# A change to a kernel

A Trainium2 kernel in raw Bass. Each change is traced through the code before it is run; then its result is given, and at the end why.

## The inputs

From the reference program:

~~~python
D_MODEL = 1024
BATCH = 1
SEQ = 512
DEPTH = 1
DIFF_HEADS = 4
DIFF_HD = 64
DIFF_VD = 2 * DIFF_HD
DIFF_W = DIFF_HEADS * DIFF_VD
NSA_HEADS = 8
NSA_KV = 2
NSA_GQ = NSA_HEADS // NSA_KV
NSA_HD = 64
NSA_W = NSA_HEADS * NSA_HD
MIX_W = DIFF_W + NSA_W
CMP_LEN = 32
CMP_STRIDE = 16
CMP_HIDDEN = 256
SLC_BLOCK = 64
SLC_TOPK = 16
WINDOW = 512
Q_BLOCK = 128
SLC_Q_CHUNK = 64
N_BUCKETS = 32
MAX_DISTANCE = 128
N_BIAS_HEADS = DIFF_HEADS + NSA_HEADS
D_FF = -(-8 * D_MODEL // (3 * 256)) * 256
NSA_KV_W = NSA_KV * NSA_HD
N_IN = 3 * DIFF_HEADS * 2 * DIFF_HD + NSA_W + 6 * NSA_KV_W + 3 * NSA_HEADS
NEG = -1e30
EPS = 1e-6
kernel_name = "hymba_diff_nsa_block"
_drawn_inputs = setup_inputs
def setup_inputs(seed: int = 0) -> dict:
    key = jax.random.key(seed)
    ks = jax.random.split(key, 24)
    f32 = jnp.float32
    nrm = lambda k, shape, s: (jax.random.normal(k, shape, f32) * s)
    gain = lambda k, shape: 1.0 + 0.05 * jax.random.normal(k, shape, f32)
    L = DEPTH
    return {
        "x": jax.random.normal(ks[0], (BATCH, SEQ, D_MODEL), f32),
        "norm1": gain(ks[1], (L, D_MODEL)),
        "w_in": nrm(ks[2], (L, D_MODEL, N_IN), D_MODEL ** -0.5),
        "lambda_q1": nrm(ks[3], (L, DIFF_HD), 0.1),
        "lambda_k1": nrm(ks[4], (L, DIFF_HD), 0.1),
        "lambda_q2": nrm(ks[5], (L, DIFF_HD), 0.1),
        "lambda_k2": nrm(ks[6], (L, DIFF_HD), 0.1),
        "diff_subln": gain(ks[7], (L, DIFF_VD)),
        "cmp_pos_k": nrm(ks[8], (L, CMP_LEN, NSA_HD), 0.5),
        "cmp_w1_k": nrm(ks[9], (L, CMP_LEN * NSA_HD, CMP_HIDDEN), (CMP_LEN * NSA_HD) ** -0.5),
        "cmp_w2_k": nrm(ks[10], (L, CMP_HIDDEN, NSA_HD), CMP_HIDDEN ** -0.5),
        "cmp_pos_v": nrm(ks[11], (L, CMP_LEN, NSA_HD), 0.5),
        "cmp_w1_v": nrm(ks[12], (L, CMP_LEN * NSA_HD, CMP_HIDDEN), (CMP_LEN * NSA_HD) ** -0.5),
        "cmp_w2_v": nrm(ks[13], (L, CMP_HIDDEN, NSA_HD), CMP_HIDDEN ** -0.5),
        "nsa_norm": gain(ks[14], (L, NSA_W)),
        "w_out": nrm(ks[15], (L, MIX_W, D_MODEL), MIX_W ** -0.5),
        "norm2": gain(ks[16], (L, D_MODEL)),
        "w_gate": nrm(ks[17], (L, D_MODEL, D_FF), D_MODEL ** -0.5),
        "w_up": nrm(ks[18], (L, D_MODEL, D_FF), D_MODEL ** -0.5),
        "w_down": nrm(ks[19], (L, D_FF, D_MODEL), D_FF ** -0.5),
        "rel_bias": nrm(ks[20], (N_BUCKETS, N_BIAS_HEADS), 0.5),
        "final_norm": gain(ks[21], (D_MODEL,)),
    }
def setup_inputs(seed=0):
    import zlib
    import numpy as np
    out = dict(_drawn_inputs(seed))
    spreads = {}
    factors = {'lambda_q1': 4.361, 'lambda_k1': 3.167, 'lambda_q2': 8.0}
    for name, (base, spread) in spreads.items():
        noise = np.random.default_rng([zlib.crc32(name.encode()), seed]).standard_normal(out[name].shape)
        drawn = base * np.exp(spread * noise) if base else spread * noise
        out[name] = __import__('jax').numpy.asarray(drawn.astype(out[name].dtype))
    for name, factor in factors.items():
        out[name] = (out[name] * factor).astype(out[name].dtype)
    return out
~~~

## The kernel

This version passes the check below. Parts that the changes do not touch are left out, as marked.

~~~python
import math
from contextlib import ExitStack
import numpy as np
import concourse.bass as bass
from concourse import mybir
F32 = mybir.dt.float32
F32R = mybir.dt.float32r
ALU = mybir.AluOpType
ACT = mybir.ActivationFunctionType
AX = mybir.AxisListType
P = 128
D = 1024
T = 512
NT = T // P
KT = D // P
DIFF_HEADS, HD = 4, 64
NSA_HEADS, GROUPS = 8, 2
HEADS_PER_GROUP = NSA_HEADS // GROUPS
NHEADS = DIFF_HEADS + NSA_HEADS
N_BUCKETS, MAX_DISTANCE = 32, 128
CMP_LEN, CMP_STRIDE, CMP_HIDDEN = 32, 16, 256
N_CMP = (T - CMP_LEN) // CMP_STRIDE + 1
NC = 32
# ... lines 24 to 28 left out
NEG = 1e30
# ... lines 30 to 39 left out
E_SLOTS = 4
# ... lines 41 to 45 left out
def shape_constants():
# ... lines 47 to 59 left out
    n = np.arange(NC)[None, :]
    hidden = (n * CMP_STRIDE + CMP_LEN - 1 > q) | (n >= N_CMP)
    cmask = np.where(hidden, np.float32(NEG), np.float32(0)).reshape(NT, P, NC).transpose(1, 0, 2)
    has = (np.arange(T) >= CMP_LEN - 1).astype(np.float32).reshape(NT, P).T
    return {"c_ident": ident, "c_choice": choice, "c_causal": np.ascontiguousarray(causal),
            "c_cmask": np.ascontiguousarray(cmask), "c_has": np.ascontiguousarray(has)}
# ... lines 66 to 70 left out
            ("og", (1, 3)), ("og", (1, 1)), ("og", (1, 0)), ("mt", 2), ("mt", 3), ("od", (0, 0)), ("od", (0, 1)), ("od", (0, 2)),
            ("od", (0, 3)), ("od", (1, 0)), ("od", (1, 1)), ("od", (1, 2)), ("od", (1, 3))]
BASE_JOBS = 4
EARLY_DIFF = 2
# ... lines 75 to 81 stand in the diff
    BEGIN += [(j, kt, 0) for j in range(2) if kt < 8] + [(j, kt - 2, 1) for j in range(2)]
PIECES = {"ht": 1, "hc": 1, "mt": 1, "og": 4, "od": 4}
ACT_UNITS = {"q": 2, "dq": 2, "k": 2, "dk": 2, "mt": 1}
DVE_UNITS = {"q": 2, "dq": 2, "k": 2, "dk": 2, "c": 2}
A11, S1, S2, A12, S3, S4, A22 = range(7)
T1, T3, T2, T4 = range(4)
PRODUCTS = [(A11, ("w", 0, 0), 0), (S3, ("sum", T3), 1), (S1, ("sum", T1), 0), (S2, ("sum", T2), 2),
            (A12, ("w", 1, 0), 0), (S4, ("w", 1, 1), 1), (A22, ("sum", T4), 0)]
# ... lines 90 to 118 left out
        for to, begin, add in SUMS:
            todo += [("mixed", to, (b,), begin, add) for b in blocks]
    for to, begin, add in OF_DOWN:
# ... lines 122 to 128 left out
    for kind, a in PROJ_JOBS:
        if kind == "h":
            chunks += [("w1", (a, q)) for q in range(4)]
        elif kind not in ("ht", "hc", "mt"):
# ... lines 133 to 141 left out
def plan_slots():
    slots = []
    groups = [(h, b) for h in range(2, NSA_HEADS) for b in range(2)]
    pairs = [(h, i) for h in range(DIFF_HEADS) for i in range(NT)]
    def nsa(h, b):
        slots.extend(("nsa", h, b, i) for i in range(NT))
    def diff(n):
# ... lines 149 to 162 left out
def hymba_block(nc, x, norm1, w_in, lambda_q1, lambda_k1, lambda_q2, lambda_k2, diff_subln,
# ... lines 164 to 168 left out
    slots = plan_slots()
# ... lines 170 to 184 left out
        kind, a = jobs[j]
# ... lines 186 to 191 left out
        if kind in ("og", "od"):
# ... lines 193 to 200 left out
        elif jobs[j][0] not in ("ht", "hc", "mt"):
# ... lines 202 to 204 left out
    def wanted(slot):
        kind, h, b, _ = slot
# ... lines 207 to 253 left out
    blk_hi_in, blk_lo_in = ([[] for _ in range(n_steps + 6)] for _ in range(2))
# ... lines 255 to 259 left out
    turned = [s for s in range(n_slots) if not (slots[s][0] == "diff" and slots[s][2] == 0)]
    turn = {s: n for n, s in enumerate(turned)}
    last_group = [s for s in range(last_nsa - NT + 1, last_nsa + 1)]
    units = []
    for s in turned:
        if slots[s][0] != "nsa" or s in last_group:
            units.append((s,))
        elif slots[s][3] == NT - 1:
            units.append(tuple(range(s - NT + 1, s + 1)))
    unit_at = {u[-1]: n for n, u in enumerate(units)}
# ... lines 270 to 278 stand in the diff
            return 0, 6 * P, 2 * P
        if kind == "diff":
            return (0, 0, (i + 1) * P) if s > last_nsa and i % 2 == 0 else (1, 0, (i + 1) * P)
        if i == NT - 1:
# ... lines 283 to 285 left out
    def held_by(s):
        which, lo, n = place_of_probs(s)
        mine = [unit_of[x_] for x_ in range(s) if x_ in turn and place_of_probs(x_)[0] == which
                and place_of_probs(x_)[1] < lo + n and lo < sum(place_of_probs(x_)[1:])]
        return max(mine, default=None)
    turns_upto = [sum(1 for x_ in turned if x_ <= s) for s in range(n_slots)]
    def last_in_slot(s):
        return s - E_SLOTS if s - E_SLOTS in turn else s - E_SLOTS + 1
    def bias_head(slot):
        return slot[1] if slot[0] == "diff" else DIFF_HEADS + slot[1]
    bias_order = []
    for s in slots:
        if s[0] != "cmp" and bias_head(s) not in bias_order:
            bias_order.append(bias_head(s))
    bias_first = {h: min(i for i, s in enumerate(slots) if s[0] != "cmp" and bias_head(s) == h) for h in bias_order}
    bias_last = {h: max(i for i, s in enumerate(slots) if s[0] != "cmp" and bias_head(s) == h) for h in bias_order}
# ... lines 302 to 305 left out
    hi_before = [sum(his.get(jobs[i][0], 0) for i in range(j)) for j in range(n_jobs)]
    with ExitStack() as ctx:
        def sem(name):
            return ctx.enter_context(nc.semaphore(name))
# ... lines 310 to 316 stand in the diff
        cols = sb("cols", [P, 56])
        relb = sb("relb", [N_BUCKETS, NHEADS])
        cmask = sb("cmask", [P, NT, NC])
        has_cmp = sb("has_cmp", [P, NT])
        lam = sb("lam", [P, 8])
        w2 = sb("w2", [P, 2, 2, HD])
        stat = sb("stat", [P, 64])
# ... lines 324 to 329 left out
        cstat = sb("cstat", [P, NT, 4, NSA_HEADS])
# ... lines 331 to 349 left out
        with ExitStack() as attention:
            mix = sb("mix", [P, NT, D], F32, attention)
            with ExitStack() as mixed:
                mixT = sb("mixT", [P, 2 * KT, T], F32R, mixed)
            q_nsa = sb("q_nsa", [P, NSA_HEADS, T], F32R, attention)
# ... lines 355 to 358 left out
            E = sb("E", [P, E_SLOTS, 512], F32, attention)
            PT = sb("PT", [P, 1024], F32, attention)
            kc_s = sb("kc_s", [P, 2, GROUPS, NC], F32R, attention)
# ... lines 362 to 413 left out
        s_qk, s_add, s_exp, s_comb = sem("s_qk"), sem("s_add"), sem("s_exp"), sem("s_comb")
        s_turn, s_pt, s_pv, s_of, s_odf = sem("s_turn"), sem("s_pt"), sem("s_pv"), sem("s_of"), sem("s_odf")
# ... lines 416 to 431 left out
        NORM_BANK = ps[2]
# ... lines 433 to 457 left out
        NORMED = [(2, 1), (3, 1), (0, 0), (1, 0), (0, 1), (1, 1), (2, 0), (3, 0)]
# ... lines 459 to 463 left out
        def taken(eng, n):
            if n == 0 or n in RUNNING:
                eng.wait_ge(s_run, 2 * ((0,) + RUNNING).index(n) + 2)
            else:
                eng.wait_ge(s_resid, max(i + 1 for i, x_ in enumerate(adds) if x_[0] == n))
# ... lines 469 to 490 left out
        def sum_part(i, what):
            kind, _, at_, _, _ = todo[i]
# ... lines 493 to 534 left out
            d = (k - down0) % (RAW_SLOTS + MORE_SLOTS)
            return d if k >= down0 and d >= RAW_SLOTS else ((down0 + d) if k >= down0 else k) % RAW_SLOTS
        def raw_at(k):
            n = slot_of(k)
# ... lines 539 to 545 stand in the diff
        def od_bank(dh, t):
            return ps[2 + 4 * dh + t] if 4 * dh + t < 6 else PROJ[t % 2]
        turned_x = [(kt, (ps[2], ps[3], ps[4], ps[5], ps[2], ps[3], ps[4], ps[5])[kt]) for kt in range(KT)]
        block = ctx.enter_context(nc.Block())
        @block.sync
        def _(sp):
            for t in range(NT):
                sp.dma_start(xres[:, t, :], x[0, t * P:(t + 1) * P, :]).then_inc(s_x[t], 16)
            def spread_bias(n):
# ... lines 555 to 557 left out
                sp.dma_start(bias_rows[h, :, :], bias_scratch[h:h + 1, :].to_broadcast([P, 384])).then_inc(s_spread[n % 3], 16)
            for k in range(len(chunks)):
# ... lines 560 to 587 left out
                else:
# ... lines 589 to 592 left out
                    sp.dma_start(dst[:, 0:chunk_cols(k)].rearrange("p (k n) -> p k n", k=src.shape[1]), src).then_inc(signal, 16)
                if k == KEYS_DONE:
                    sp.wait_ge(s_dup[3], 32)
                for i in [i for i in range(len(copy_at)) if copy_at[i] == k]:
                    _, to, _, begin, _ = todo[i]
                    if i >= 4:
                        sp.wait_ge(s_copied[i % 4], 16 * (i // 4))
                    sp.dma_start(sum_part(i, ("sum", to)), sum_part(i, ("w",) + begin)).then_inc(s_copied[i % 4], 16)
# ... lines 601 to 627 left out
        def _(pool):
# ... lines 629 to 646 left out
            def add_sum(i):
                kind, to, at_, begin, add = todo[i]
# ... lines 649 to 683 left out
        def _(pe):
# ... lines 685 to 688 left out
            def turn_residual(i):
                kt, bank = turned_x[i]
                for t in range(NT):
                    mm = nc.tensor.transpose(bank[:, t * P:(t + 1) * P], xres[:, t, kt * P:(kt + 1) * P], ident[:, :])
                mm.then_inc(s_tp, 1)
# ... lines 694 to 696 left out
            def columns(bank, k, kt):
                hi, lo = wv_hi(k)[:, kt * P:(kt + 1) * P], wv_lo(k)[:, kt * P:(kt + 1) * P]
# ... lines 699 to 701 left out
            def columns_low_last(bank, k, kt):
                hi, lo = wv_hi(k)[:, kt * P:(kt + 1) * P], wv_lo(k)[:, kt * P:(kt + 1) * P]
# ... lines 704 to 708 left out
            def proj_piece(j, piece):
# ... lines 710 to 717 left out
                if kind in ("og", "od"):
# ... lines 719 to 725 left out
                    mm = three(bank[:, :], mix_hi(f)[:, t * P:(t + 1) * P], mix_lo(f)[:, t * P:(t + 1) * P],
                               wv_hi(kw)[:, c:c + 512], wv_lo(kw)[:, c:c + 512], piece == 0, piece == 3)
                elif kind == "mt":
                    if a >= 4:
                        pe.wait_ge(s_of, of_upto[unit_of[last_nsa if a == 7 else cmp_last]])
                    else:
                        pe.wait_ge(s_scaled, a + 1)
                    for t in range(NT):
                        mm = nc.tensor.transpose(bank[:, t * P:(t + 1) * P], mix[:, t, a * P:(a + 1) * P], ident[:, :])
                elif kind in ("vg", "dv"):
# ... lines 736 to 740 left out
                    for kt in range(2 * (piece % 4), 2 * (piece % 4) + 2):
                        kw = chunks_of(j)[kt // 4]
                        c = (kt % 4) * n
                        mm = three(o, xT_hi[:, kt, t * P:(t + 1) * P], xT_lo[:, kt, t * P:(t + 1) * P],
                                   wv_hi(kw)[:, c:c + n], wv_lo(kw)[:, c:c + n], kt == 0, kt == KT - 1)
                elif kind == "h":
# ... lines 747 to 751 left out
                    for jj in range(2):
# ... lines 753 to 756 left out
                        mm = nc.tensor.matmul(o, both, wv_lo(kw)[:, c:c + CMP_HIDDEN], start=False,
                                              stop=piece == 7 and jj == 1)
                    if piece % 2 == 1 and piece < 7:
                        mm.then_inc(s_w1, 1)
                elif kind == "ht":
                    pe.wait_ge(s_gelu, 1)
                    for kv in range(2):
                        for m in range(2):
                            c = (2 * kv + m) * GROUPS * NC
                            mm = nc.tensor.transpose(bank[:, c:c + GROUPS * NC], hid_rows[:, 2 * kv + m, :],
                                                     ident[0:GROUPS * NC, 0:GROUPS * NC])
                elif kind == "hc":
                    pe.wait_ge(s_small, 16 * 4)
                    pe.wait_ge(s_evac, job_of[("ht", 0)] + 1)
                    for m in range(2):
                        nc.tensor.matmul(bank[0:HD, 0:GROUPS * NC], w2[:, 0, m, :], hid[:, 0, m * GROUPS * NC:(m + 1) * GROUPS * NC], start=m == 0, stop=m == 1)
                    for g in range(GROUPS):
                        for m in range(2):
                            mm = nc.tensor.matmul(bank[0:NC, P + g * HD:P + (g + 1) * HD], hid[:, 1, (m * GROUPS + g) * NC:(m * GROUPS + g + 1) * NC],
                                                  w2[:, 1, m, :], start=m == 0, stop=m == 1)
                else:
                    mm = columns(bank, chunks_of(j)[0], piece)
                if piece == PIECES.get(kind, 8) - 1:
                    mm.then_inc(s_job, 1)
            def proj_job(j):
                for piece in range(PIECES.get(jobs[j][0], 8)):
# ... lines 783 to 802 stand in the diff
                        q = q_nsa[:, h, i * P:(i + 1) * P]
                        k_hi = k_nsa[:, 0, 2 * b + h // HEADS_PER_GROUP, 0:n]
                        k_lo = k_nsa[:, 1, 2 * b + h // HEADS_PER_GROUP, 0:n]
                    else:
# ... lines 807 to 809 left out
                    mm = nc.tensor.matmul(bank[:, 0:n], q, k_lo, start=False, stop=True)
                mm.then_inc(s_qk, 1)
            def turn_probs(s):
                if s not in turn:
                    return
                kind, h, b, i = slots[s]
                n = turn[s]
                if kind == "diff":
                    pe.wait_ge(s_comb, sum(1 for z in turned[:n + 1] if slots[z][0] == "diff"))
                else:
                    pe.wait_ge(s_exp, s + 1)
                if n >= 2:
                    pe.wait_ge(s_pt, n - 1)
                for j in range(2 if kind == "cmp" else i + 1):
                    mm = nc.tensor.transpose(TURN[n % 2][:, j * P:(j + 1) * P], E[:, s % E_SLOTS, j * P:(j + 1) * P],
                                             ident[:, :])
                mm.then_inc(s_turn, 1)
            def values(s):
                if s not in unit_at:
# ... lines 829 to 841 stand in the diff
                        mm = nc.tensor.matmul(bank[:, g * 256:(g + 1) * 256], probs(s)[:, g * P:(g + 1) * P],
                                              vc_bd[:, g, :], start=True, stop=True)
                elif len(units[n]) > 1:
                    for s_ in units[n]:
                        i = slots[s_][3]
                        for j in range(i + 1):
                            v = v_nsa[:, b, j, g * HD:(g + 1) * HD]
                            for half in (0, HD):
                                mm = nc.tensor.matmul(bank[half:half + HD, i * HD:(i + 1) * HD],
                                                      probs(s_)[:, j * P + half:j * P + half + HD], v,
                                                      start=j == 0, stop=j == i)
                else:
# ... lines 854 to 860 stand in the diff
            keep_warm(WARM)
            pe.wait_ge(s_btab, 16 * 3)
            nc.tensor.matmul(ps[6][0:NHEADS, 0:384], relb[:, :], choice[:, :], start=True, stop=True).then_inc(s_bvec_p, 1)
            pe.wait_ge(s_ident, 16)
            def turn_x(t, kts):
                for kt in kts:
                    mm = nc.tensor.transpose(ps[kt][:, t * P:(t + 1) * P], mix[:, t, kt * P:(kt + 1) * P], ident[:, :])
                    if t == NT - 1:
                        mm.then_inc(s_tp, 1)
            for t in range(NT):
                pe.wait_ge(s_norm, t + 1)
                turn_x(t, range(6))
                if t == 1:
                    pe.wait_ge(s_rows, 16 * 6)
                    nc.tensor.transpose(ps[7][:, 0:N_ROWS], rows[0:N_ROWS, :], ident[0:N_ROWS, 0:N_ROWS]).then_inc(s_cols_t, 1)
# ... lines 876 to 893 left out
            for j in range(2):
                pe.wait_ge(s_split, j + 1)
                for kt in range(KT):
                    mm = nc.tensor.matmul(PROJ[j][:, :], wv_lo(j)[:, kt * P:(kt + 1) * P], xT_hi[:, kt, :], start=False,
                                          stop=kt == KT - 1)
                mm.then_inc(s_job, 1)
# ... lines 900 to 919 left out
            pe.wait_ge(s_exp, n_slots)
            pe.wait_ge(s_comb, DIFF_HEADS * NT)
            pe.wait_ge(s_pt, len(turned))
# ... lines 923 to 927 left out
            pe.wait_ge(s_odf, od_upto[-1])
            pe.wait_ge(s_of, of_upto[-1])
# ... lines 930 to 959 left out
            for kind, bank in (("gate", GATE[0]), ("up", UP[0])):
                for kt in range(4, KT):
                    mm = columns_low_last(bank, index[(kind, 0)], kt)
                mm.then_inc(s_chunk, 1)
            for f in range(1, F0):
                for kind, bank, read in (("gate", GATE[f % 2], s_gn), ("up", UP[f % 2], s_un)):
# ... lines 966 to 969 left out
                    for kt in range(KT):
                        mm = columns(bank, k, kt)
                    mm.then_inc(s_chunk, 1)
                    if k == index[("gate", 1)]:
                        pe.wait_ge(s_inv, 3 + NT)
                        for t in range(NT):
                            mm = nc.tensor.transpose(NORM_BANK[:, t * P:(t + 1) * P], stat[:, 52 + t:53 + t].to_broadcast([P, P]), ident[:, :])
# ... lines 977 to 983 left out
            for p_ in range(N_PAIR):
                for j in range(N_UNIT):
# ... lines 986 to 997 left out
                    for z in range(2):
                        o = bank[:, HALF * z:HALF * z + HALF]
                        for kt in range(4):
# ... lines 1001 to 1003 left out
                            mm = nc.tensor.matmul(o, wv_lo(k)[:, w], x_hi(a)[:, kt, :], start=False, stop=kt == 3)
                    mm.then_inc(s_chunk, 1)
            unit_taken(pe, N_UNIT * N_PAIR - 5)
            for n in range(N_PROD):
# ... lines 1008 to 1012 left out
                for g in range(GROUPS_M - LAST_GROUPS if n == N_PROD - 1 else GROUPS_M):
                    product_ready(n, g)
                    for m in range(*tiles_of(g)):
                        for u in range(2):
                            mm = product(n, g, u, m)
                    mm.then_inc(s_chunk, 1)
# ... lines 1019 to 1021 left out
            for u in range(2):
                for g in range(GROUPS_M - LAST_GROUPS, GROUPS_M):
                    for m in range(*tiles_of(g)):
                        mm = product(n, g, u, m)
                mm.then_inc(s_last, 1)
        @block.scalar
        def _(act):
            def weights_hi(k):
# ... lines 1030 to 1040 left out
                nc.scalar.copy(wv_hi(k)[:, 0:n], raw_at(k)[:, 0:n]).then_inc(s_whi, 1)
            def square(src, junk, col, n):
                if n >= 2:
                    act.wait_ge(s_ss, n - 1)
                nc.scalar.activation(junk, src, ACT.Square, accum_out=stat[:, col:col + 1]).then_inc(s_ss, 1)
            def root(a, b, width, bias=None):
                nc.scalar.activation(stat[:, 32 + a:32 + b], stat[:, a:b], ACT.Sqrt, scale=1.0 / width,
                                     bias=eps[:, 0:1] if bias is None else bias).then_inc(s_root, 1)
            def mixed_root(a, b, n):
                act.wait_ge(s_dvar, n)
                nc.scalar.activation(stat[:, 32 + a:32 + b], stat[:, a:b], ACT.Sqrt).then_inc(s_root, 1)
            def split_hi(n, kt, bank, gain):
                act.wait_ge(s_tp, n + 1)
                nc.scalar.activation(xT_hi[:, kt, :], bank[:, :], ACT.Copy, scale=cols[:, gain:gain + 1]).then_inc(s_thi, 1)
            def evac_hi(j, unit):
# ... lines 1056 to 1058 left out
                if kind == "mt":
                    gain = C_NSA + a - 4 if a >= 4 else C_SUB
                    nc.scalar.activation(mix_hi(a), bank[:, :], ACT.Copy, scale=cols[:, gain:gain + 1]).then_inc(s_mthi, 1)
# ... lines 1062 to 1067 left out
                if kind in ("q", "dq"):
                    q = q_nsa[:, 2 * a + unit, :] if kind == "q" else q_diff[:, a % 2, unit, :]
                    nc.scalar.activation(q[0:HD, :], bank[half, :], ACT.Copy, scale=-SCALE).then_inc(s_hi, 1)
                elif kind == "dk":
                    nc.scalar.activation(k_diff[half, a % 2, 0, unit, :], bank[half, :], ACT.Copy).then_inc(s_hi, 1)
                else:
                    k_ = k_nsa[:, 0, 2 * (a == "kw") + unit, :]
                    nc.scalar.activation(k_[0:HD, :], bank[half, :], ACT.Copy).then_inc(s_hi, 1)
                    nc.scalar.activation(k_[HD:P, :], bank[half, :], ACT.Copy).then_inc(s_hi, 1)
            def block_hi(a):
                act.wait_ge(s_evac, job_of[("c", a)] + 1)
                nc.scalar.copy(blk[a][:, :, 0, :], blk_sum(a).rearrange("p (l n) -> p l n", l=16)).then_inc(s_blkhi, 1)
# ... lines 1080 to 1082 left out
            def compressed_key_hi():
                act.wait_ge(s_job, job_of[("hc", 0)] + 1)
                nc.scalar.copy(kc_s[0:HD, 0, :, :].rearrange("p g n -> p (g n)"),
                               PROJ[job_of[("hc", 0)] % 2][0:HD, 0:GROUPS * NC]).then_inc(s_kchi, 1)
# ... lines 1087 to 1094 left out
            def exps(s):
                kind, h, b, i = slots[s]
                n = 256 if kind == "cmp" else (i + 1) * P
                act.wait_ge(s_add, s + 1)
                if s >= E_SLOTS and slots[s][:3] != ("diff", h, 1):
# ... lines 1100 to 1109 stand in the diff
                    return
                kind, h, b, i = slots[s]
                n = turn[s]
                w = 256 if kind == "cmp" else (i + 1) * P
                act.wait_ge(s_turn, n + 1)
                if held_by(s) is not None:
                    act.wait_ge(s_pv, held_by(s) + 1)
                nc.scalar.copy(probs(s), TURN[n % 2][:, 0:w]).then_inc(s_pt, 1)
            def gather_diff(s):
                if s not in unit_at or slots[s][0] != "diff":
# ... lines 1120 to 1133 stand in the diff
                    weights_hi(k + SPLIT_SLOTS)
            act.dma_start(relb[:, :], rel_bias).then_inc(s_btab, 16)
            act.dma_start(choice[:, :], c_choice).then_inc(s_btab, 16)
            act.dma_start(causal[:, :], c_causal).then_inc(s_btab, 16)
            act.wait_ge(s_zero, 1)
            nc.scalar.activation(stat[:, 63:64], stat[:, 62:63], ACT.Sqrt)
            for t in range(NT):
                act.wait_ge(s_x[t], 16)
                e = 2 * (t % 2)
                square(xres[:, t, :], E[:, e:e + 2, :].rearrange("p a b -> p (a b)"), 20 + t, t)
# ... lines 1144 to 1160 left out
            nc.scalar.activation(gates[:, :, :], gates[:, :, :], ACT.Exp, scale=-1.0).then_inc(s_gexp, 1)
            weights_hi(6)
            weights_hi(7)
            for s in range(n_steps + 6):
# ... lines 1165 to 1183 left out
                if s == LAMBDA_STEP:
                    act.wait_ge(s_lamdot, 1)
                    nc.scalar.activation(lam[:, 2:4], lam[:, 0:2], ACT.Exp).then_inc(s_lamexp, 1)
                if s == ended[job_of[("h", 1)]] + 2:
                    gelu()
                if last_nsa - NT < s - 6 <= last_nsa:
                    t = slots[s - 6][3]
                    act.wait_ge(s_of, of_upto[unit_of[s - 6]])
# ... lines 1192 to 1219 left out
            nc.scalar.copy(norm_b[:, :], NORM_BANK[:, :]).then_inc(s_nb, 1)
            act.wait_ge(s_evac, n_jobs)
            act.dma_start(x_save.rearrange("t p n -> p t n"), xres[:, :, :]).then_inc(s_saved, 16)
            def form_high(n, g):
                m0, m1 = tiles_of(g)
                nc.scalar.copy(high(n, m0, m1), form(PRODUCTS[n][0], m0, m1)).then_inc(s_fhi, 1)
            def first_high(m):
                act.wait_ge(s_prod, 2 * m + 1)
                nc.scalar.copy(high(0, m, m + 1), form(A11, m, m + 1)).then_inc(s_fhi, 1)
# ... lines 1229 to 1274 left out
            def root_last(n):
                t, _ = NORMED[n]
# ... lines 1277 to 1301 left out
            nc.scalar.activation(xlast[:, NT - 1, 512:1024], xlast[:, NT - 1, 512:1024], ACT.Copy,
                                 scale=stat[:, 59:60]).then_inc(s_ya, 1)
# ... lines 1304 to 1306 left out
        def _(dve):
            chain = [0]
            def link(ins):
                chain[0] += 1
                ins.then_inc(s_dve, 1)
                dve.wait_ge(s_dve, chain[0])
# ... lines 1313 to 1329 left out
            def mean_squares(h0, h1):
# ... lines 1331 to 1338 left out
                nc.vector.scalar_tensor_tensor(out=stat[:, 4 + a:4 + b], in0=stat[:, 4 + a:4 + b], scalar=1.0 / P,
                                               in1=share, op0=ALU.mult, op1=ALU.add).then_inc(s_dvar, 1)
# ... lines 1341 to 1350 left out
            def evac(j, unit):
# ... lines 1352 to 1355 left out
                if kind == "c":
# ... lines 1357 to 1359 left out
                    for par in range(2):
# ... lines 1361 to 1363 left out
                        ins = nc.vector.tensor_tensor(z[par * HD:(par + 1) * HD, :, unit, 0:N_CMP], src,
# ... lines 1365 to 1373 left out
                elif kind == "h":
                    high, low = (bank[z * GROUPS * NC:(z + 1) * GROUPS * NC, 0:CMP_HIDDEN].rearrange("p (m n) -> p m n", m=2)
# ... lines 1376 to 1378 left out
                    ins = nc.vector.tensor_tensor(z, high, z, ALU.add)
# ... lines 1380 to 1391 left out
                elif kind == "mt":
                    dve.wait_ge(s_mthi, mt_order.index(a) + 1)
                    gain = C_NSA + a - 4 if a >= 4 else C_SUB
                    ins = nc.vector.scalar_tensor_tensor(out=mix_lo(a), in0=bank[:, :], scalar=cols[:, gain:gain + 1],
                                                         in1=mix_hi(a).bitcast(F32), op0=ALU.mult, op1=ALU.subtract)
                elif kind == "og":
# ... lines 1398 to 1400 left out
                    ins = nc.vector.scalar_tensor_tensor(out=z, in0=bank[:, :], scalar=stat[:, 32 + t:33 + t], in1=z,
                                                         op0=ALU.mult, op1=ALU.add)
                elif kind == "od":
                    dh, t = a
                    z = xres[:, t, dh * 512:(dh + 1) * 512]
                    ins = nc.vector.tensor_tensor(z, z, bank[:, :], ALU.add)
                elif kind in ("q", "dq"):
                    dve.wait_ge(s_hi, hi_before[j] + unit + 1)
                    q = q_nsa[:, 2 * a + unit, :] if kind == "q" else q_diff[:, a % 2, unit, :]
                    ins = nc.vector.scalar_tensor_tensor(out=q[HD:P, :], in0=bank[half, :], scalar=-SCALE,
                                                         in1=q[0:HD, :].bitcast(F32), op0=ALU.mult, op1=ALU.subtract)
                elif kind == "dk":
                    dve.wait_ge(s_hi, hi_before[j] + unit + 1)
                    hi, lo = (k_diff[half, a % 2, z, unit, :] for z in range(2))
                    ins = nc.vector.tensor_tensor(lo, bank[half, :], hi.bitcast(F32), ALU.subtract)
                else:
                    hi, lo = (k_nsa[:, z, 2 * (a == "kw") + unit, :] for z in range(2))
                    dve.wait_ge(s_hi, hi_before[j] + 2 * unit + 2)
                    for rows_ in (slice(0, HD), slice(HD, P)):
                        ins = nc.vector.tensor_tensor(lo[rows_, :], bank[half, :], hi[rows_, :].bitcast(F32), ALU.subtract)
# ... lines 1421 to 1426 left out
                nc.vector.tensor_tensor(blk[a][:, z, 1, :], blk_sum(a).rearrange("p (l n) -> p l n", l=16)[:, z, :],
                                        blk[a][:, z, 0, :].bitcast(F32), ALU.subtract).then_inc(s_blklo, 1)
            def evac_job(j):
                for u in range(DVE_UNITS.get(jobs[j][0], 1)):
# ... lines 1431 to 1441 stand in the diff
                    return
                n = (i + 1) * P
                m = bias_order.index(bias_head(slots[s]))
                dve.wait_ge(s_bias[m % BIAS_SLOTS], 16 * (m // BIAS_SLOTS + 1))
                nc.vector.tensor_tensor_reduce(out=bank[:, 0:n], in0=bank[:, 0:n],
                                               in1=bias[:, m % BIAS_SLOTS, 512 - n:512], scale=1.0, scalar=3.0e38,
                                               op0=ALU.add, op1=ALU.min, accum_out=nmax[:, s % 8:s % 8 + 1]).then_inc(s_add, 1)
            def weigh(s):
                kind, h, b, i = slots[s]
                dve.wait_ge(s_exp, s + 1)
                if kind == "cmp":
                    z = E[:, s % E_SLOTS, 0:256].rearrange("p (h n) -> p h n", n=NC)
                    link(nc.vector.tensor_reduce(cstat[:, i, 1, :], z, AX.X, ALU.add))
                    link(nc.vector.reciprocal(cstat[:, i, 2, :], cstat[:, i, 1, :]))
                    g0 = gates[:, i, :].rearrange("p (h c) -> p h c", c=3)[:, :, 0]
                    link(nc.vector.scalar_tensor_tensor(out=cstat[:, i, 3, :], in0=g0, scalar=has_cmp[:, i:i + 1],
                                                        in1=cstat[:, i, 2, :], op0=ALU.mult, op1=ALU.mult))
                    return
                if kind == "diff" and b == 0:
                    return
                if kind == "nsa" and i == NT - 1:
                    c = 3 * h + 1 + b
                    z = slice(s - NT + 1, s + 1)
                    link(nc.vector.reciprocal(ssum[:, z], ssum[:, z]))
                    for t in range(NT):
                        z = slice(s - NT + 1 + t, s - NT + 2 + t)
                        ins = nc.vector.tensor_scalar(coef[:, z], ssum[:, z], gates[:, t, c:c + 1], None, ALU.mult)
# ... lines 1469 to 1475 stand in the diff
                    dve.wait_ge(s_turn, turns_upto[last_in_slot(s)])
                    nc.vector.scalar_tensor_tensor(out=E[:, s % E_SLOTS, 0:n], in0=e1, scalar=coef[:, s:s + 1], in1=e0,
                                                   op0=ALU.mult, op1=ALU.add).then_inc(s_comb, 1)
            def gather(s):
                if s not in unit_at or slots[s][0] == "diff":
# ... lines 1481 to 1487 stand in the diff
                    if b or h >= late_head:
                        dve.wait_ge(s_of, of_upto[n] - 1)
# ... lines 1490 to 1496 stand in the diff
                            ins = nc.vector.scalar_tensor_tensor(out=m, in0=z, scalar=coef[:, s_:s_ + 1], in1=m,
                                                                 op0=ALU.mult, op1=ALU.add)
                    ins.then_inc(s_of, 1)
                else:
                    i = slots[s][3]
                    dve.wait_ge(s_of, of_upto[n] - 1)
                    for h in range(NSA_HEADS):
                        z, c = bank[:, h * HD:(h + 1) * HD], cstat[:, i, 3, h:h + 1]
                        m = mix[:, i, 512 + h * HD:512 + (h + 1) * HD]
                        if h < late_head:
                            ins = nc.vector.scalar_tensor_tensor(out=m, in0=z, scalar=c, in1=m, op0=ALU.mult, op1=ALU.add)
                        else:
                            ins = nc.vector.tensor_scalar(m, z, c, None, ALU.mult)
                    ins.then_inc(s_of, 1)
            nc.vector.memset(eps[:, :], EPS)
            nc.vector.memset(stat[:, 60:64], 1.0).then_inc(s_zero, 1)
# ... lines 1513 to 1515 left out
            for t in range(NT):
                invert(20 + t, 21 + t)
                nc.vector.tensor_scalar(mix[:, t, :], xres[:, t, :], stat[:, 52 + t:53 + t], None, ALU.mult).then_inc(s_norm, 1)
                if t == 1:
                    dve.wait_ge(s_bvec_p, 1)
                    nc.vector.tensor_tensor(bias_vec[:, :], ps[6][0:NHEADS, 0:384], causal[:, :], ALU.add).then_inc(s_bvec, 1)
# ... lines 1522 to 1582 left out
            def sum_halves():
                nc.vector.tensor_tensor(stat[:, 20:24], stat[:, 20:24], stat[:, 24:28], ALU.add).then_inc(s_half, 1)
# ... lines 1585 to 1621 left out
            def x_sum(n):
# ... lines 1623 to 1625 left out
                low, high_ = x_full[:, 0:4, late_], x_full[:, 4:8, late_]
                to, a, b, op = ((S1, low, high_, ALU.subtract), (S3, x_raw(A11), low, ALU.subtract),
# ... lines 1628 to 1750 left out
            for u in range(2):
# ... lines 1752 to 1757 left out
                ins = nc.vector.scalar_tensor_tensor(out=z, in0=z, scalar=stat[:, 56 + t:57 + t], in1=final_g[:, 0:512],
# ... lines 1759 to 1777 left out
        args.append(nc.dram_tensor(name, a.shape, mybir.dt.from_np(a.dtype), kind="ExternalInput").ap())
# ... lines 1779 to 1784 left out
~~~

## The check

Each version is built for the chip and then run in the instruction-level simulator with its race detector on. The run must end, and the outputs must be finite and agree with the reference within bounds. A version can fail by a data race, a semaphore race, a deadlock, NaN or inf, wrong values, a read of memory that it has not written, or a refusal by the build. The simulator fills memory that was never written with NaN and refuses most reads of bytes that still belong to an earlier tile.

## Change 1, to the kernel above

~~~diff
--- before.py
+++ after.py
@@ -75,7 +75,10 @@
 LAMBDA_AFTER = 5
 DOUBLE_LATE = 1
 LAMBDA_STEP = 8
-STEP_PIECES = (2, 2, 3, 0, 3, 1, 5, 2, 1, 4, 2, 0, 3, 2, 6, 5, 2, 7, 2, 1, 1, 1, 3, 0, 1, 5, 1, 3, 5, 1, 1, 0, 3, 3, 9, 0, 2, 1, 1, 2, 3, 0, 0, 3, 2, 1, 0, 0, 0, 2, 3, 2, 2, 0, 1, 0, 3, 2, 4, 2, 0, 1, 2, 1, 3, 2, 1, 0, 2, 1, 1, 1, 0, 0, 1, 1, 3, 1, 0, 2, 2, 1, 0, 0, 2, 0, 0, 1, 0, 1, 1, 0, 4, 0, 2, 1, 4, 0, 4, 0, 2, 1, 4)
+STEP_PIECES = (2, 2, 3, 1, 2, 1, 4, 3, 1, 4, 1, 0, 4, 2, 5, 6, 2, 7, 1, 2, 1, 1, 2, 0, 2, 5, 1, 3,
+               4, 2, 1, 0, 3, 2, 9, 1, 2, 1, 1, 2, 2, 1, 0, 3, 2, 0, 1, 0, 0, 2, 3, 1, 2, 0, 1, 1,
+               3, 1, 3, 3, 1, 1, 2, 0, 2, 3, 1, 0, 3, 0, 0, 2, 0, 0, 2, 1, 3, 0, 0, 3, 2, 1, 0, 0,
+               2, 0, 0, 1, 0, 1, 1, 0, 4, 0, 2, 1, 4, 0, 4, 0, 2, 1, 4)
 BEGIN = [(0, 0, 0), (0, 1, 0), (0, 0, 1), (0, 2, 0), (0, 1, 1), (0, 3, 0), (1, 0, 0), (1, 1, 0), (1, 0, 1), (1, 1, 1),
          (1, 2, 0), (1, 3, 0)]
 for kt in range(4, 10):
@@ -270,9 +273,18 @@
     unit_of = {s: n for n, u in enumerate(units) for s in u}
     of_upto = [sum(1 for u in units[:n + 1] if slots[u[0]][0] != "diff") for n in range(len(units))]
     od_upto = [n + 1 - of_upto[n] for n in range(len(units))]
-    ending = unit_of[last_group[0]]
-    out_of = [(n - ending + 1) % 2 if n >= ending else 0 if slots[u[0]][0] == "nsa" else 1 for n, u in enumerate(units)]
-    shared = {n: max([m for m in range(n) if out_of[m] == out_of[n]], default=None) for n in range(len(units))}
+    def out_columns(n):
+        kind, _, _, i = slots[units[n][-1]]
+        if kind == "cmp":
+            return 0, 8 * HD
+        if kind == "diff":
+            lo = 4 * HD + P * (od_upto[n] % 2)
+            return lo, lo + P
+        return (0, 4 * HD) if len(units[n]) > 1 else (i * HD, (i + 1) * HD)
+    def out_before(n, kinds):
+        lo, hi = out_columns(n)
+        mine = [m for m in range(n) if slots[units[m][0]][0] in kinds and out_columns(m)[0] < hi and lo < out_columns(m)[1]]
+        return max(mine, default=None)
     def place_of_probs(s):
         kind, h, b, i = slots[s]
         if kind == "cmp":
@@ -310,7 +322,7 @@
         def sb(name, shape, dt=F32, stack=ctx):
             return stack.enter_context(nc.sbuf_tensor(name, shape, dt))
         ps = [ctx.enter_context(nc.psum_tensor(f"bank{b}", [P, 512], F32)) for b in range(8)]
-        PROJ, SCORE, TURN, OUTP = ps[0:2], ps[2:4], ps[4:6], ps[6:8]
+        PROJ, SCORE, TURN, OUT = ps[0:2], [ps[2], ps[3], ps[6]], ps[4:6], ps[7]
         GATE, UP = ps[6:8], ps[0:2]
         FOUR = [[ps[6], ps[7], ps[0], ps[1]], [ps[2], ps[3], ps[4], ps[5]]]
         ident = sb("ident", [P, P])
@@ -539,7 +551,9 @@
             return raw_more[:, n - RAW_SLOTS, :] if n >= RAW_SLOTS else raw[:, n, :]
         def low_done(eng, k):
             eng.wait_ge(s_dlo if by_dve[k] else s_split, sum(by_dve[m] == by_dve[k] for m in range(k + 1)))
-        SHARE = OUTP[out_of[-1]][:, 256:512]
+        SHARE = OUT[:, 0:256]
+        def out_place(n):
+            return OUT[:, out_columns(n)[0]:out_columns(n)[1]]
         def probs(s):
             which, lo, n = place_of_probs(s)
             return (PT, sq)[which][:, lo:lo + n]
@@ -783,20 +797,19 @@
                     proj_piece(j, piece)
             def scores(s):
                 kind, h, b, i = slots[s]
-                bank = SCORE[s % 2]
+                bank = SCORE[s % 3]
                 pe.wait_ge(s_evac, needed(slots[s], ("q", "k", "dq", "dk", "hc")))
                 if kind == "diff":
                     pe.wait_ge(s_dup[h], 32)
-                if s >= 2 and slots[s - 2][0] == "diff" and slots[s - 2][2] == 1:
-                    pe.wait_ge(s_comb, sum(1 for z in slots[:s - 1] if z[0] == "diff" and z[2] == 1))
-                elif s >= 2:
-                    pe.wait_ge(s_exp, s - 1)
+                if s >= 3 and slots[s - 3][0] == "diff" and slots[s - 3][2] == 1:
+                    pe.wait_ge(s_comb, sum(1 for z in slots[:s - 2] if z[0] == "diff" and z[2] == 1))
+                elif s >= 3:
+                    pe.wait_ge(s_exp, s - 2)
                 if kind == "cmp":
                     for hh in range(NSA_HEADS):
-                        q = q_nsa[:, hh, i * P:(i + 1) * P]
-                        o = bank[:, hh * NC:(hh + 1) * NC]
-                        nc.tensor.matmul(o, q, kc_s[:, 0, hh // HEADS_PER_GROUP, :], start=True, stop=False)
-                        mm = nc.tensor.matmul(o, q, kc_s[:, 1, hh // HEADS_PER_GROUP, :], start=False, stop=True)
+                        o = bank[:, :].rearrange("p (z h n) -> p z h n", z=2, h=NSA_HEADS)[:, :, hh, :]
+                        mm = nc.tensor.matmul(o, q_nsa[:, hh, i * P:(i + 1) * P], kc_s[:, :, hh // HEADS_PER_GROUP, :],
+                                              start=True, stop=True)
                 else:
                     n = (i + 1) * P
                     if kind == "nsa":
@@ -829,13 +842,13 @@
                     return
                 n = unit_at[s]
                 kind, h, b, _ = slots[s]
-                bank = OUTP[out_of[n]]
+                bank = out_place(n)
                 pe.wait_ge(s_evac, needed(slots[s], ("dv",)))
                 pe.wait_ge(s_pt, turn[s] + 1)
-                if shared[n] is not None and slots[units[shared[n]][0]][0] == "diff":
-                    pe.wait_ge(s_odf, od_upto[shared[n]])
-                elif shared[n] is not None:
-                    pe.wait_ge(s_of, of_upto[shared[n]])
+                if out_before(n, ("diff",)) is not None:
+                    pe.wait_ge(s_odf, od_upto[out_before(n, ("diff",))])
+                if out_before(n, ("nsa", "cmp")) is not None:
+                    pe.wait_ge(s_of, of_upto[out_before(n, ("nsa", "cmp"))])
                 g = h // HEADS_PER_GROUP
                 if kind == "cmp":
                     for g in range(GROUPS):
@@ -854,7 +867,7 @@
                     i = slots[s][3]
                     for j in range(i + 1):
                         v = v_nsa[:, b, j, g * HD:(g + 1) * HD] if kind == "nsa" else v_diff[:, j, h * P:(h + 1) * P]
-                        mm = nc.tensor.matmul(bank[:, 0:v.shape[1]], probs(s)[:, j * P:(j + 1) * P], v,
+                        mm = nc.tensor.matmul(bank[:, :], probs(s)[:, j * P:(j + 1) * P], v,
                                               start=j == 0, stop=j == i)
                 mm.then_inc(s_pv, 1)
             pe.wait_ge(s_ones, 1)
@@ -1100,10 +1113,10 @@
                     act.wait_ge(s_turn, turns_upto[last_in_slot(s)])
                 total = dsum[:, 4 * h + i:4 * h + i + 1] if kind == "diff" and b == 0 else ssum[:, s:s + 1]
                 if kind == "cmp":
-                    nc.scalar.activation(E[:, s % E_SLOTS, 0:n], SCORE[s % 2][:, 0:n], ACT.Exp, scale=-1.0).then_inc(s_exp, 1)
+                    nc.scalar.activation(E[:, s % E_SLOTS, 0:n], SCORE[s % 3][:, 0:n], ACT.Exp, scale=-1.0).then_inc(s_exp, 1)
                 else:
-                    to = SCORE[s % 2] if kind == "diff" and b == 1 else E[:, s % E_SLOTS, :]
-                    nc.scalar.activation(to[:, 0:n], SCORE[s % 2][:, 0:n], ACT.Exp, scale=-1.0,
+                    to = SCORE[s % 3] if kind == "diff" and b == 1 else E[:, s % E_SLOTS, :]
+                    nc.scalar.activation(to[:, 0:n], SCORE[s % 3][:, 0:n], ACT.Exp, scale=-1.0,
                                          bias=nmax[:, s % 8:s % 8 + 1], accum_out=total).then_inc(s_exp, 1)
             def copy_turned(s):
                 if s not in turn:
@@ -1120,14 +1133,15 @@
                     return
                 _, h, _, i = slots[s]
                 n = unit_at[s]
-                bank = OUTP[out_of[n]]
+                bank = out_place(n)
                 act.wait_ge(s_pv, n + 1)
-                nc.scalar.copy(mix[:, i, h * P:(h + 1) * P], bank[:, 0:P])
+                nc.scalar.copy(mix[:, i, h * P:(h + 1) * P], bank[:, :])
                 c = 4 + 4 * h + i
-                nc.scalar.activation(bank[:, P:2 * P], bank[:, 0:P], ACT.Square, accum_out=stat[:, c:c + 1]).then_inc(s_odf, 1)
+                nc.scalar.activation(bank[:, :], bank[:, :], ACT.Square, accum_out=stat[:, c:c + 1]).then_inc(s_odf, 1)
             def norm_shares(h0, h1):
                 a, b = 4 * h0, 4 * h1
                 act.wait_ge(s_odf, od_upto[-1])
+                act.wait_ge(s_of, of_upto[-1])
                 nc.scalar.activation(SHARE[:, a:b], dsum[:, a:b], ACT.Square, scale=math.sqrt(EPS)).then_inc(s_share, 1)
             def free_weights(j):
                 for k in frees[j]:
@@ -1431,11 +1445,14 @@
                     evac(j, u)
             def add_bias(s):
                 kind, h, b, i = slots[s]
-                bank = SCORE[s % 2]
+                bank = SCORE[s % 3]
                 dve.wait_ge(s_qk, s + 1)
                 if kind == "cmp":
                     z = bank[:, 0:NSA_HEADS * NC].rearrange("p (h n) -> p h n", n=NC)
-                    link(nc.vector.tensor_tensor(z, z, cmask[:, i, :].unsqueeze(1).to_broadcast([P, NSA_HEADS, NC]), ALU.add))
+                    of_low = bank[:, NSA_HEADS * NC:2 * NSA_HEADS * NC].rearrange("p (h n) -> p h n", n=NC)
+                    low = E[:, s % E_SLOTS, NSA_HEADS * NC:2 * NSA_HEADS * NC].rearrange("p (h n) -> p h n", n=NC)
+                    link(nc.vector.tensor_tensor(low, of_low, cmask[:, i, :].unsqueeze(1).to_broadcast([P, NSA_HEADS, NC]), ALU.add))
+                    link(nc.vector.tensor_tensor(z, z, low, ALU.add))
                     link(nc.vector.tensor_reduce(cstat[:, i, 0, :], z, AX.X, ALU.min))
                     nc.vector.tensor_tensor(z, z, cstat[:, i, 0, :].unsqueeze(2).to_broadcast([P, NSA_HEADS, NC]),
                                             ALU.subtract).then_inc(s_add, 1)
@@ -1469,7 +1486,7 @@
                     ins.then_inc(s_coefs, 1)
                 elif kind == "diff":
                     n = (i + 1) * P
-                    e0, e1 = E[:, (s - 1) % E_SLOTS, 0:n], SCORE[s % 2][:, 0:n]
+                    e0, e1 = E[:, (s - 1) % E_SLOTS, 0:n], SCORE[s % 3][:, 0:n]
                     link(nc.vector.reciprocal(ssum[:, s:s + 1], ssum[:, s:s + 1]))
                     link(nc.vector.tensor_scalar(coef[:, s:s + 1], dsum[:, 4 * h + i:4 * h + i + 1], lam[:, 6:7],
                                                  ssum[:, s:s + 1], ALU.mult, ALU.mult))
@@ -1481,7 +1498,7 @@
                     return
                 kind, h, b, _ = slots[s]
                 n = unit_at[s]
-                bank = OUTP[out_of[n]]
+                bank = out_place(n)
                 dve.wait_ge(s_pv, n + 1)
                 if kind == "nsa":
                     dve.wait_ge(s_coefs, sum(1 for z in slots[:s] if z[0] == "nsa" and z[3] == NT - 1) + 1)
@@ -1490,7 +1507,7 @@
                     for s_ in units[n]:
                         i = slots[s_][3]
                         m = mix[:, i, 512 + h * HD:512 + (h + 1) * HD]
-                        z = bank[:, i * HD:(i + 1) * HD] if len(units[n]) > 1 else bank[:, 0:HD]
+                        z = bank[:, i * HD:(i + 1) * HD] if len(units[n]) > 1 else bank[:, :]
                         if b == 0 and h < late_head:
                             ins = nc.vector.tensor_scalar(m, z, coef[:, s_:s_ + 1], None, ALU.mult)
                         else:
~~~

### Trace

1. The hunks, in order.
- `STEP_PIECES`: projection pieces move between steps.
- `out_columns`/`out_before` replace `ending`, `out_of` and `shared`; they read `od_upto`.
- Banks: `SCORE` becomes ps[2], ps[3], ps[6]; `OUT` is ps[7] alone.
- `SHARE = OUT[:, 0:256]`; new `out_place`.
- `scores`: `s % 3`, waits on `s_comb`/`s_exp` shifted; the cmp matmul merges hi and lo with a strided output.
- `values`: `out_place(n)`, waits on `s_odf` and `s_of`; output `bank[:, :]`.
- `exps`: `s % 3`.
- `gather_diff`: Square in place on `bank[:, :]`; `norm_shares` gains an `s_of` wait.
- `add_bias`: `s % 3`; a new DVE write to `E[:, s % 4, 256:512]`, and a second add.
- `weigh`: `s % 3`.
- `gather`: `out_place(n)`, `bank[:, :]`.

2. `STEP_PIECES` totals. Running sums, old against new: after 4 steps 7 and 8; after 5, 10 and 10; after 8, 18 and 18; after 28, 66 and 66. The last 19 entries are identical. The entries between give old 69 (indices 28 to 55: 46; 56 to 83: 35 minus recount) and need a direct count. Indices 28 to 55: old 5,1,1,0,3,3,9,0,2,1,1,2,3,0,0,3,2,1,0,0,0,2,3,2,2,0,1,0 = 47; new 4,2,1,0,3,2,9,1,2,1,1,2,2,1,0,3,2,0,1,0,0,2,3,1,2,0,1,1 = 46. Indices 56 to 83: old = 35; new 3,1,3,3,1,1,2,0,2,3,1,0,3,0,0,2,0,0,2,1,3,0,0,3,2,1,0,0 = 36. The figure 69 above was wrong; both sides give 82, so totals agree. The lines that turn these counts into `ended` are left out.

3. Score bank reuse. Slot s overwrites the bank of slot s−3. For s=3 the wait is `s_exp >= 1`, the exp of slot 0, whose `s_add` wait also covers the DVE bias add. Where slot s−3 is diff with b=1, `slots[:s - 2]` includes index s−3, so `s_comb` counts its combine. The three readers all use `s % 3`. First use of ps[6] as a score bank is s=2. Earlier ps[6] held the bias vector, read by DVE at t=1 under `s_bvec_p`. `scores` waits on `s_evac`, which DVE increments later in its own queue, after that read. `nmax[:, s % 8]` has 8 columns, against a lead of 3 slots. No overwrite comes early.

4. The cmp matmul. The view is 2×8×32 = 512 columns. `o` is [128, 2, 32] at columns hh·32 and 256+hh·32. The moving operand `kc_s[:, :, g, :]` is [128, 2, 32], 64 columns, with matching counts. Every matmul has `start=True`, so nothing accumulates. Hi products land in 0:256 and lo products in 256:512, which is what `z` and `of_low` read. Each DVE instruction has one PSUM input. The sum z + (low + cmask) equals the old hi + lo + mask.

5. The new write `low = E[:, s % 4, 256:512]`. Its only printed wait is `dve.wait_ge(s_qk, s + 1)`. The previous holder of that E slot is slot s−4. ACT wrote it in `exps(s-4)`; `scores(s)` waited on `s_exp >= s-2`, which orders that write. PE reads it in `turn_probs(s-4)`, columns 0:(i+1)·128, reaching 256 when i ≥ 2. ACT guards its own E write with `act.wait_ge(s_turn, turns_upto[last_in_slot(s)])`, and `weigh` does too; `add_bias` has no such wait. The order holds only if the transposes of s−4 precede `scores(s)` on PE, where the Trainium skill, "TensorE: Matmul & The Clock Gate", has matmuls completing in program order. That step order and the slot list are left out, so this stays open.

6. Columns in ps[7]. cmp takes 0:512. A grouped nsa unit takes 0:256. Diff unit one has `od_upto` = 1 and takes 384:512; unit two takes 256:384; they alternate. Last-group units i=0..3 take 0:64, 64:128, 128:192, 192:256. Shapes agree: `bank[:, :]` is 128 wide for `v_diff` and 64 wide for `v_nsa`. `out_before` finds the latest unit with overlapping columns, so byte reuse is guarded. The in-place Square follows the copy on ACT; both read the bank and the Square writes it afterwards.

7. Accumulation in one bank. Units issue one after another on PE, and each group finishes before the next `start=True`. The Trainium skill, "PSUM — Partial Sum Buffer", states that a first matmul clears bits and leaves data. Finished results therefore survive. The half 0 and half 64 groups use different quadrants.

8. Are two engines kept off ps[7] at once? The same PSUM page states that two engines on one bank × quadrant collide even at disjoint columns, and that guards must go by bank. Every unit covers all 128 partitions.
- Last group: `units.append((s,))` makes four consecutive single units. For unit i=1, columns 64:128, the test against i=0 is `0 < 128 and 64 < 64`, which is false. `out_before` returns an earlier grouped or cmp unit, so the `s_of` wait does not cover i=0.
- Its other waits are `s_evac` and `s_pt >= turn[s]+1`. `copy_turned` waits on `s_turn` and on `s_pv`, none of which DVE's `gather` of i=0 increments.
- DVE `gather(i=0)` waits `s_pv >= n+1` and then reads ps[7][:, 0:64], just as PE is free to write 64:128.
- The old `out_of` alternated banks from `ending`, and `shared` waited on the last user of the whole bank. That wait is gone.

9. The diff units show the same gap. After `last_nsa`, the unit at 256:384 waits on `s_odf` for the unit two back. ACT's copy and Square on 384:512 for the unit one back are unordered with PE's write. Earlier, an nsa group at 0:256 has `out_before(n, ("diff",))` = None, since 256 < 256 fails. ACT's `gather_diff` and DVE's `gather` also have no wait on each other. An indirect chain through `s_exp`, `s_pt` or `s_add` depends on the left-out step order, but it would have to serialise every adjacent pair.

10. `norm_shares` writes `SHARE` in 0:256 after `s_odf >= od_upto[-1]` and `s_of >= of_upto[-1]`. All gathers, and so all value matmuls, are complete. In the kernel that passes, PE already waits for the same values, so they are reachable; the placement of `norm_shares` in ACT's queue is left out.

11. Weighing. Shapes, values and counts hold (steps 2 to 4, 6, 7, 10). The E write of step 5 is a possible race. The fault shown by printed lines is in steps 8 and 9: PE writes ps[7] while ACT or DVE access other columns of that bank, with waits chosen by column overlap only. It recurs at other adjacent units. The forecast is failure by a PSUM bank conflict on ps[7].

Verdict before the run: it fails with a data race (chance of passing: 17 in 100).

### Result

The version failed with a data race.

~~~text
PsumBankConflict: PSUM bank conflict (core 0): PE WRITE(bank7) and the earlier DVE READ(bank7) both use PSUM bank 7, partitions 0-31, and nothing orders them: the earlier instruction is DVE instruction #167 and engine PE is only synchronized with DVE instructions through #158.
Prior Instruction I-7538 : DVE TensorScalarPtr out=[dt.float32@mix_set+3712:[[4096, 128], [1, 64]]] in=[dt.float32@bank7_set+192:[[512, 128], [1, 64]], dt.float32@coef_set+19:[[100, 128], [1, 1]]] op0=AluOpType.mult reverse0=False op1=AluOpType.bypass reverse1=False apply_transpose=False is_tensor_scalar_addr=False is_scalar_tensor_tensor=False is_tensor_tensor_scan=False negate_second_output=False  update:S[s_of]++1
Current Instruction I-1775 :  PE Matmult wait:S[s_pt]>=21 out=[dt.float32@bank7_set+384:[[512, 128], [1, 128]]] in=[dt.float32@v_diff_set:[[2048, 128], [1, 128]], dt.float32@sq_set:[[512, 128], [1, 128]]] start_tensor_calc=True stop_tensor_calc=True tile_size=(128, 128) tile_position=(0, 0)  update:S[s_pv]++1
~~~

## Trying a fix

Steps 8 and 9 found it: PE's I-1775 writes a diff unit at bank7 column 384 while DVE #167, a grouped gather, reads column 192, and PE knows DVE only through #158. The column test in `out_before` must go. Step 5's E write gets a `s_turn` wait too.

~~~diff
--- before.py
+++ after.py
@@ -283,6 +283,5 @@
         return (0, 4 * HD) if len(units[n]) > 1 else (i * HD, (i + 1) * HD)
     def out_before(n, kinds):
-        lo, hi = out_columns(n)
-        mine = [m for m in range(n) if slots[units[m][0]][0] in kinds and out_columns(m)[0] < hi and lo < out_columns(m)[1]]
+        mine = [m for m in range(n) if slots[units[m][0]][0] in kinds]
         return max(mine, default=None)
     def place_of_probs(s):
@@ -1449,4 +1448,6 @@
                 dve.wait_ge(s_qk, s + 1)
                 if kind == "cmp":
+                    if s >= E_SLOTS:
+                        dve.wait_ge(s_turn, turns_upto[s - E_SLOTS])
                     z = bank[:, 0:NSA_HEADS * NC].rearrange("p (h n) -> p h n", n=NC)
                     of_low = bank[:, NSA_HEADS * NC:2 * NSA_HEADS * NC].rearrange("p (h n) -> p h n", n=NC)
~~~

Before each unit PE now waits for every earlier gather, on `s_of` and on `s_odf`, whatever the columns. Through `s_pv` this also orders ACT's and DVE's uses of ps[7] against each other. The `s_turn` wait orders the E write after the transposes of slot s−4. The new risk is a deadlock: consecutive last-group units now wait on each other, and the step order is left out. Each gather likely falls early enough, so a pass is favoured. Chance of passing: 77 in 100.

The patched version passed the check.

The run confirms the bank-wide wait. The patch cures the fault, but a unit's matmuls no longer overlap any earlier gather, so the column split in `out_columns` buys no overlap. The last-group units do not wait on each other: PE's matmuls for each wait only for the gathers of earlier units. Steps 8 and 9 found the rule, not the reported pair. The added `s_turn` wait and the forecast's gather order rested on left-out lines; no run tested that wait alone. The patched version was not run on a chip.

## Why change 1 failed

The deciding rule, in the Trainium skill, "PSUM — Partial Sum Buffer": two engines must not use one bank × quadrant unordered, even at disjoint columns. In the original kernel `out_of` sent nsa units to ps[6] and the others to ps[7] until `ending`, and `shared` waited on the bank's last user.

On a chip an overlap would raise `PSUM_COLLISION` and can corrupt the reads (not run).

The trace in hindsight. Step 8 decided it with the right cause: waits by column overlap in one bank. Its example pair (last group) is not the reported one; step 9 came nearer but tested diff after diff and nsa after diff, not diff writing after an nsa gather.

Step 2's "running sums" slip: "69" was withdrawn in place; other counts in it are false too. After 28 steps both lists give 68, not 66; indices 28 to 55 give 47 and 47, not 47 and 46; indices 56 to 83 give 37 and 37, not 35 and 36. Both sides therefore give 84, not 82, and the conclusion that the totals agree stands.

Step 7's "each group finishes before the next `start=True`" is false inside a grouped nsa unit: the `half` loop stands inside the `j` loop, so for i ≥ 1 the groups at half 0 and half 64 are open together. They use different quadrants, as the step adds, so its conclusion stands.

Steps 2, 5, 9 and 10 rested on left-out lines. The message settles step 9's doubt for this pair: no indirect chain orders it. Step 5's race stays unproven: the failing run reported only the bank conflict, and the patched version guards the `low` write with its own wait. Step 8's and 9's other pairs were not reported; the patched version orders them all.

To carry over. When a change packs several matmul outputs into one PSUM bank at disjoint columns, check that every two accesses to the same bank × quadrant by different engines among PE, ACT and DVE are ordered, directly or through a chain of waits, and not only those to the same columns.
